# Transformer stack with latent attention, gated memory, token mixing and feed-forward

A Trainium2 kernel in raw Bass, and a series of changes to it. Each change is traced through the code, then its result is given.

The kernel carries 256 tokens of 2048 channels through latent attention, a gated memory layer, a mixing layer and a feed-forward part. Weights stream by DMA from the sync queue into four `raw` slots; ScalarE copies each half of kind `w` to `WH` in float32r and VectorE leaves the remainder in `WL`, so that `mul` can add three matmuls per weight tile into a PSUM bank. Most intermediates are slices of one SBUF tensor, `AR`, whose words are reused from phase to phase. Generators such as `proj` yield at every fourth `k`, and `pipe` and `go` interleave them with attention stages. Order across engines comes from `Queue`: `mark` adds one to an engine's semaphore on an instruction, and `wait` holds another queue until that count is reached.

## The inputs

The reference program's inputs, by name, type and shape:

~~~text
x: float32 [1, 256, 2048]
positions: int32 [1, 256]
mla_w_in: float32 [1, 2048, 3136]
mla_q_norm: float32 [1, 512]
mla_w_qb: float32 [1, 512, 3072]
mla_kv_norm: float32 [1, 512]
mla_w_kvb: float32 [1, 512, 4096]
mla_w_out: float32 [1, 2048, 2048]
ml_w_in: float32 [1, 2048, 8208]
ml_conv_w: float32 [1, 4, 2048]
ml_conv_b: float32 [1, 2048]
ml_gate_b: float32 [1, 16]
ml_head_norm: float32 [1, 2048]
ml_w_out: float32 [1, 2048, 2048]
ln_w: float32 [2, 2048]
ln_b: float32 [2, 2048]
w_in_2: float32 [1, 2048, 5400]
w_out_2: float32 [1, 2048, 2048]
norm_mix_2: float32 [1, 2048]
norm_ffn_2: float32 [1, 2048]
q_gain_2: float32 [1, 64]
k_gain_2: float32 [1, 64]
cmp_pos_2: float32 [1, 2, 32, 64]
cmp_w1_2: float32 [1, 2, 2048, 64]
cmp_w2_2: float32 [1, 2, 64, 64]
rel_table_2: float32 [32, 8]
conv_w_2: float32 [1, 3, 512]
sgu_w_2: float32 [1, 8, 128, 128]
sgu_b_2: float32 [1, 8, 128]
group_gain_2: float32 [1, 2048]
w_ffn_gate_2: float32 [1, 2048, 5632]
w_ffn_up_2: float32 [1, 2048, 5632]
w_ffn_down_2: float32 [1, 5632, 2048]
~~~

## The kernel

This version passes the check below. Parts that the changes do not touch are left out, as marked.

~~~python
from contextlib import ExitStack
import numpy as np
import concourse.bass as bass
from concourse import mybir
F32 = mybir.dt.float32
I32 = mybir.dt.int32
FR = mybir.dt.float32r
ALU = mybir.AluOpType
ACT = mybir.ActivationFunctionType
AX = mybir.AxisListType.X
T = 256
DM = 2048
NEG = -1.0e30
EPS = 1e-6
ALPHA = 4.0 ** 0.25
HCOLS = 1024
NRAW = 4
NW = 4
DEFER = 3
LAG = 1
FFN_HALF = 22
KO = 4
def tile_order(n_blocks, nk, ko):
    order = [(b, k) for k in range(nk) for b in range(ko)]
    return order + [(b, k) for b in range(ko, n_blocks) for k in range(nk)]
def weight_tiles():
    tiles = []
    def t_blocks(src, blocks, rows, ko=0, row0=0):
        for b, k in tile_order(len(blocks), rows // 128, ko):
            tiles.append((src, row0 + k * 128, blocks[b], "w"))
    def r(a, n):
        return list(range(a, a + n))
    t_blocks("mla_w_in", [r(128 * b, 128) for b in range(8)] + [r(1024, 64) * 2], DM, KO)
    t_blocks("mla_w_in", [r(1088 + 128 * b, 128) for b in range(16)], DM)
# ... lines 35 to 76 left out
def tile_width(t):
    return 128 if t[3] == "bd" else len(t[2])
# ... lines 79 to 90 left out
def mix_rows():
    rows = []
    for i in range(4):
        rows += list(range(64 * i, 64 * i + 64)) + list(range(64 * (4 + i), 64 * (4 + i) + 64))
    return np.array(list(range(512, 2048)) + rows)
PCOL = {}
# ... lines 97 to 102 left out
NP = _n
CCOL = {}
# ... lines 105 to 110 left out
NC_ = _n
def rel_bucket(n):
    n = np.maximum(n, 0)
    nf = np.maximum(n, 1).astype(np.float32)
    large = 16 + (np.log(nf / np.float32(16)) / np.float32(np.log(64.0)) * np.float32(16)).astype(np.int32)
    return np.where(n < 16, n, np.minimum(large, 31))
def constants():
    c = np.zeros((128, NC_), np.float32)
    def put(name, a):
        a = np.asarray(a, np.float32)
        o, w = CCOL[name]
        c[:a.shape[0], o:o + a.shape[1]] = a
# ... lines 123 to 144 left out
    put("invf", np.tile(f, 4)[:, None])
# ... lines 146 to 148 left out
    put("eps", np.tile([[1e-6, 1e-5, np.pi / 2, 0.0]], (128, 1)))
    return c, late
class Queue:
    def __init__(self, eng, sem):
        self.eng, self.sem, self.n, self.seen = eng, sem, 0, {}
    def wait(self, *toks):
        for t in toks:
            if t is None:
                continue
            if isinstance(t, list):
                self.wait(*t)
                continue
            s, v = t
            if self.seen.get(id(s), 0) < v:
                self.eng.wait_ge(s, v)
                self.seen[id(s)] = v
    def mark(self, ins):
        ins.then_inc(self.sem, 1)
        self.n += 1
        return (self.sem, self.n)
    def last(self):
        return (self.sem, self.n) if self.n else None
class Ahead(dict):
    def __init__(self, work, n):
        super().__init__()
        self.work, self.n, self.made = work, n, 0
    def __getitem__(self, k):
        while self.made <= k + self.n and next(self.work, "end") != "end":
            self.made += 1
        return super().__getitem__(k)
def build(nc, dr, out, dumps):
    with ExitStack() as ctx:
        def sem(name):
            return ctx.enter_context(nc.semaphore(name))
        top = [nc.sbuf_base + 31 & ~31]
        def sb(name, cols, dt=F32, at=None):
            if at is None:
                at = top[0]
                top[0] += -(-4 * cols // 32) * 32
            return nc.alloc_sbuf_tensor_at(name, [128, cols], dt, offset=at)
# ... lines 189 to 193 left out
        X = sb("X", 4096)
        xh0 = top[0]
        XH = sb("XH", 4096, FR)
        xl0 = top[0]
        XL = sb("XL", 4096, FR)
        raw = sb("raw", NRAW * 2 * HCOLS)
        WH = sb("WH", NW * HCOLS, FR)
        WL = sb("WL", NW * HCOLS, FR)
# ... lines 202 to 204 left out
        AR = sb("AR", 21504, at=a0_)
        def ar(o, n):
            return AR[:, o:o + n]
        def ar_r(name, o, n):
            return sb(name, n, FR, at=a0_ + 4 * o)
        bank = [ctx.enter_context(nc.psum_tensor(f"bank{i}", [128, 512], F32)) for i in range(8)]
        PE = Queue(nc.tensor, sem("s_pe"))
        DV = Queue(nc.vector, sem("s_dve"))
        AC = Queue(nc.scalar, sem("s_act"))
        SP = Queue(nc.sync, sem("s_sp"))
# ... lines 215 to 223 left out
        def V_(name, *a, w=(), **k):
            DV.wait(*w)
            return DV.mark(vec[name](*a, **k))
        def V(name, *a, w=(), **k):
            DV.wait(DV.last())
            return V_(name, *a, w=w, **k)
        def A_(out_, in_, func, w=(), **k):
            AC.wait(*w)
            return AC.mark(nc.scalar.activation(out_, in_, func, **k))
        def A(out_, in_, func, w=(), **k):
            AC.wait(AC.last())
            return A_(out_, in_, func, w=w, **k)
        def mm(o, lhsT, rhs, start, stop):
            return nc.tensor.matmul(o, lhsT, rhs, start=start, stop=stop)
        def P(name, rows=128):
            o, w = PCOL[name]
            return pv[0:rows, o:o + w]
        def C(name, rows=128):
            o, w = CCOL[name]
            return cst[0:rows, o:o + w]
        def blk(t, i, n=1):
            return t[:, i * T:(i + n) * T]
        def prev(d, i):
            return d[i] if i >= 0 else None
        def pipe(n, stages, filler=None, pieces=0, at=(0,)):
            slots, k, done = (n + len(stages) - 1) * len(at), 0, 0
            for step in range(n + len(stages) - 1):
                for s in range(len(stages) - 1, -1, -1):
                    if s in at:
                        k += 1
                        go(filler, pieces * k // slots - done)
                        done = pieces * k // slots
                    if 0 <= step - s < n:
                        stages[s](step - s)
        def then(*gens):
            for g in gens:
                yield from g
        def go(gen, n=None):
            while gen is not None and (n is None or n > 0):
                if next(gen, "end") == "end":
                    return
                n = None if n is None else n - 1
        tiles = weight_tiles()
        places, kinds = pack_tiles(tiles)
        n_units = len(kinds) // 2
        last_tile = {}
        for i, (hf, c) in enumerate(places):
            last_tile[hf] = i
        split_no, n_ = {}, 0
        for hf, kd in enumerate(kinds):
            if kd == "w":
                split_no[hf] = n_
                n_ += 1
        st = {"tile": 0, "split": 0, "loaded": -1}
        left = {u: [kd != "none" for kd in kinds[2 * u:2 * u + 2]].count(True) for u in range(n_units)}
        freed = {u: [] for u in range(n_units)}
        read_by_pe, split_done, half_split = {}, {}, []
        def raw_half(hf):
            o = (hf // 2 % NRAW) * 2 * HCOLS + (hf % 2) * HCOLS
            return raw[:, o:o + HCOLS]
        def landed(hf):
            u = hf // 2
            return (s_raw[u % NRAW], 16 * (u // NRAW + 1))
        def load(u):
            if u >= NRAW:
                SP.wait(freed[u - NRAW])
            o = (u % NRAW) * 2 * HCOLS
            nc.sync.dma_start(raw[:, o:o + 2 * HCOLS], dr["W"][u]).then_inc(s_raw[u % NRAW], 16)
            st["loaded"] = u
        def raw_read(hf, tok):
            u = hf // 2
            left[u] -= 1
            freed[u].append(tok)
            if left[u] == 0 and u + NRAW < n_units:
                load(u + NRAW)
        def pump():
            while st["split"] < len(kinds):
                hf = st["split"]
                if kinds[hf] != "w":
                    st["split"] += 1
                    continue
                i = split_no[hf]
                if hf // 2 > st["loaded"] or (i >= NW and i - NW + LAG not in read_by_pe):
                    return
                o = (i % NW) * HCOLS
                wh, wl = WH[:, o:o + HCOLS], WL[:, o:o + HCOLS]
                free_ = read_by_pe[i - NW] if i >= NW else None
                t = A_(wh, raw_half(hf), ACT.Copy, w=[landed(hf), free_])
                half_split.append((st["tile"], hf, wh, wl, t, free_))
                st["split"] += 1
        def end_splits(n):
            while half_split and st["tile"] - half_split[0][0] >= n:
                _, hf, wh, wl, t, free_ = half_split.pop(0)
                split_done[hf] = V_("tt", wl, raw_half(hf), wh.bitcast(F32), ALU.subtract, w=[t, landed(hf), free_])
                raw_read(hf, split_done[hf])
        def take():
            i = st["tile"]
            st["tile"] += 1
            hf, c = places[i]
            w = tile_width(tiles[i])
            end_splits(DEFER)
            if kinds[hf] == "w":
                if hf not in split_done:
                    end_splits(0)
                PE.wait(split_done[hf])
                o = (split_no[hf] % NW) * HCOLS + c
                return WH[:, o:o + w], WL[:, o:o + w]
            PE.wait(landed(hf))
            return raw_half(hf)[:, c:c + w]
        def used(ins):
            i = st["tile"] - 1
            hf = places[i][0]
            if last_tile[hf] != i:
                return None
            t = PE.mark(ins)
            if kinds[hf] == "w":
                read_by_pe[split_no[hf]] = t
            else:
                raw_read(hf, t)
            pump()
            return t
        free = {i: None for i in range(8)}
        BIG = [0, 1, 2]
        turn = [0]
        busy = set()
        def freed_by(b, tok):
            free[b] = tok
            busy.discard(b)
        def next_bank():
            b = next(b for i in range(3) if (b := BIG[(turn[0] + i) % len(BIG)]) not in busy)
            turn[0] += 1
            busy.add(b)
            PE.wait(free[b])
            return b
        def mul(o, wt, xh, xl, first, last):
            wh, wl = wt
            o = o[0:wh.shape[1], :]
            mm(o, wh, xh, first, False)
            mm(o, wh, xl, False, False)
            return mm(o, wl, xh, False, last)
        def proj(n_blocks, xh, xl, nk, evac, ko=0, rdy=None, pre=None):
            due = []
            last = {}
            kb = [0, 1, 2, 3]
            at = {}
            for n, k in tile_order(n_blocks, nk, ko):
                if k == 0:
                    if n < ko:
                        at[n] = kb[n]
                        PE.wait(free[kb[n]])
                    else:
                        at[n] = next_bank()
                if rdy is not None:
                    PE.wait(rdy[k])
                wt = take()
                ins = mul(bank[at[n]][:, 0:T], wt, blk(xh, k), blk(xl, k), k == 0, k == nk - 1)
                t = used(ins)
                if k == nk - 1:
                    last[n] = t or PE.mark(ins)
                    if n == ko - 1 and pre is not None:
                        pre()
                    if n >= ko:
                        due.append(n)
                    elif n == ko - 1:
                        for m in range(ko):
                            freed_by(at[m], evac(m, bank[at[m]][:, 0:T], last[m]))
                if due and (due[0] < n and k == 3 or n == n_blocks - 1 and k == nk - 1):
                    while due:
                        m = due.pop(0)
                        freed_by(at[m], evac(m, bank[at[m]][:, 0:T], last[m]))
                if k % 4 == 3:
                    yield
        def proj_tm(n_blocks, xh, xl, nk, width, evac, every=4):
            for n in range(n_blocks):
                bs = [next_bank(), next_bank()]
                for k in range(nk):
                    wh, wl = take()
                    for tb in range(2):
                        o = bank[bs[tb]][:, 0:width]
                        s = slice(k * T + tb * 128, k * T + (tb + 1) * 128)
                        mm(o, xh[:, s], wh, k == 0, False)
                        mm(o, xh[:, s], wl, False, False)
                        ins = mm(o, xl[:, s], wh, False, k == nk - 1)
                    t = used(ins)
                    if k % every == every - 1 and k < nk - 1:
                        yield
                tk = t or PE.mark(ins)
                for tb in range(2):
                    freed_by(bs[tb], evac(n, tb, bank[bs[tb]], tk))
                yield
        ones = C("ones")
        ident = C("ident")
        def total(src, w, n=1, b=4):
            PE.wait(free[b], *w)
            for k in range(n):
                ins = mm(bank[b][:, 0:T], ones, src[:, k * T:(k + 1) * T], k == 0, k == n - 1)
            return PE.mark(ins)
        def rstd(dst, src, n, eps_col, w=()):
            o = CCOL["eps"][0] + eps_col
            rows = dst.shape[0]
            A(dst, src, ACT.Ln, scale=1.0 / n, bias=cst[0:rows, o:o + 1], w=w)
            return A(dst, dst, ACT.Exp, scale=-0.5)
        def halves(src, hi, lo, w=(), scale=None):
            if scale is None:
                t = A_(hi, src, ACT.Copy, w=w)
                return V_("tt", lo, src, hi.bitcast(F32), ALU.subtract, w=[t])
            t = A_(hi, src, ACT.Copy, scale=scale, w=w)
            return V_("stt", lo, src, scale, hi.bitcast(F32), ALU.mult, ALU.subtract, w=[t])
        def scaled_halves(src, gains, rs, hi, lo, t):
            th, out_ = {}, []
            for i in range(5):
                if i < 4:
                    t2 = V_("stt", blk(src, i), blk(src, i), gains[:, i:i + 1], rs, ALU.mult, ALU.mult, w=[t])
                    th[i] = A_(blk(hi, i), blk(src, i), ACT.Copy, w=[t2])
                if i > 0:
                    out_.append(V_("tt", blk(lo, i - 1), blk(src, i - 1), blk(hi, i - 1).bitcast(F32),
                                   ALU.subtract, w=[th[i - 1]]))
            return out_
        dump_n = [0]
        def dump(name, ap):
            if name in dumps:
                nc.scalar.wait_ge(DV.sem, DV.n)
                nc.scalar.wait_ge(AC.sem, AC.n)
                nc.scalar.dma_start(dumps[name], ap).then_inc(s_out, 16)
                dump_n[0] += 1
                nc.scalar.wait_ge(s_out, 16 * dump_n[0])
                t = AC.mark(nc.scalar.activation(small[:, 63:64], cst[:, 0:1], ACT.Copy))
                DV.wait(t)
                PE.wait(t)
        for q in range(4):
            nc.sync.dma_start(X[:, q * 1024:(q + 1) * 1024], dr["x"][:, q * 1024:(q + 1) * 1024]).then_inc(s_x[q], 16)
            if q == 0:
                load(0)
        posi = sb("posi", T, I32, at=a0_ + 4 * 19456)
        for u in range(1, NRAW):
            load(u)
        nc.scalar.dma_start(posi[:, :], dr["pos"][0:1, :].broadcast_to([128, T])).then_inc(s_pos, 16)
        nc.scalar.dma_start(pv[:, :], dr["pv"][:, :]).then_inc(s_pv, 16)
        nc.scalar.dma_start(cst[:, :], dr["cst"][:, :]).then_inc(s_cst, 16)
        t_cst, t_pv = (s_cst, 16), (s_pv, 16)
        rdy = {}
        for q in range(4):
            s = slice(q * 1024, (q + 1) * 1024)
            t = halves(X[:, s], XH[:, s], XL[:, s], w=[(s_x[q], 16)])
            if q == 0:
                pump()
                end_splits(0)
            for k in range(4 * q, 4 * q + 4):
                rdy[k] = t
        Vt, Z = ar(0, 4096), ar(4096, 4096)
        CH, CL, KH, KL = (ar_r(n, 8192 + 1024 * i, 1024) for i, n in enumerate(("CH", "CL", "KH", "KL")))
        qr = [ar(12288, 1024), ar(13312, 1024)]
        krm = ar(14336, 2048)
        cos, sin = ar(16384, 256), ar(16640, 256)
        Pm = [ar(o, 384) for o in (16896, 17280, 19712, 20096)]
        PT = [ar(17664 + 384 * i, 384) for i in range(2)]
        gt = [ar(18432 + 256 * i, 256) for i in range(2)]
        rt = [ar(18944 + 256 * i, 256) for i in range(2)]
        posf, ang, tmp = ar(19712, 256), ar(19968, 256), ar(20224, 256)
        rsx, rsy = ar(20480, 256), ar(20736, 256)
        ko_ = ar(20992, 512)
        qn = sb("QN", 4096, at=xh0)
        kn = sb("KN", 4096, at=xl0)
        cq, ckv, sqc, krT, kr12 = ar(0, 1024), ar(1024, 1024), ar(2048, 1024), AR[0:64, 3072:3328], ar(3328, 512)
        def ev_c(n, ps, tk):
            if n == 8:
                return V_("copy", krT, ps[0:64, :], w=[tk])
            return V_("copy", (cq if n < 4 else ckv)[:, n % 4 * T:(n % 4 + 1) * T], ps, w=[tk])
        cp_ = proj(9, XH, XL, 16, ev_c, ko=KO, rdy=rdy)
        go(cp_, 20)
        DV.wait(t_cst, t_pv)
# ... lines 495 to 519 left out
        def ev_zm(n, ps, tk):
            if raw_z[0] == n:
                raw_z[0] += 1
                return A_(blk(Z, n), ps, ACT.Copy, w=[tk])
            return A_(blk(Z, n), ps, ACT.Silu, w=[tk])
# ... lines 525 to 590 left out
        def st_scores(h):
            while h // 4 not in t_grp:
                go(gen, 1)
            S = bank[3 + h % 2]
# ... lines 595 to 604 left out
        def st_max(h):
            S, m = bank[3 + h % 2], mx[h % 2]
            V_("red", m[:, 0:1], S[:, 0:128], AX, ALU.max, w=[tk_s[h], prev(tk_e, h - 2)])
            V_("red", m[:, 1:2], S[:, 128:384], AX, ALU.max)
            tk_n[h] = V("ts", m, m, -sc, None, ALU.mult)
        def st_exp(h):
            S, m = bank[3 + h % 2], mx[h % 2]
            A_(Pm[h % 4][:, 0:128], S[:, 0:128], ACT.Exp, scale=sc, bias=m[:, 0:1], accum_out=ss[h % 2][:, 0:1],
               w=[tk_n[h], prev(tk_t, h - 4), prev(tk_r, h - 2)])
            tk_e[h] = A_(Pm[h % 4][:, 128:384], S[:, 128:384], ACT.Exp, scale=sc, bias=m[:, 1:2],
                         accum_out=ss[h % 2][:, 1:2])
            free[3 + h % 2] = tk_e[h]
        def st_norm(h):
            s, p = ss[h % 2], Pm[h % 4]
            V_("recip", s, s, w=[tk_e[h]])
            V("ts", p[:, 0:128], p[:, 0:128], s[:, 0:1], None, ALU.mult)
            tk_r[h] = V_("ts", p[:, 128:384], p[:, 128:384], s[:, 1:2], None, ALU.mult)
        def st_turn(h):
            b, p = bank[5 + h % 2], Pm[h % 4]
            PE.wait(free[5 + h % 2], tk_r[h])
            for j in range(3):
                ins = nc.tensor.transpose(b[:, 128 * j:128 * j + 128], p[:, 128 * j:128 * j + 128], ident)
            tk_t[h] = PE.mark(ins)
        def st_copy(h):
            tk_c[h] = free[5 + h % 2] = A_(PT[h % 2], bank[5 + h % 2][:, 0:384], ACT.Copy,
                                           w=[tk_t[h], prev(tk_o, h - 2)])
        def st_pv(h):
            PE.wait(tk_c[h], free[7])
            mm(bank[7][:, 0:T], Vt[:, h * 128:(h + 1) * 128], PT[h % 2][:, 0:256], True, False)
            tk_o[h] = PE.mark(mm(bank[7][:, 128:T], Vt[:, 2048 + h * 128:2048 + (h + 1) * 128],
                                 PT[h % 2][:, 256:384], False, True))
        def st_gate(h):
            tk_g[h] = free[7] = V_("tt", gt[h % 2], bank[7][:, 0:T], blk(Z, h), ALU.mult,
                                   w=[tk_o[h], prev(tk_h, h - 2), t_z])
            rdy[h] = halves(gt[h % 2], blk(XH, h), blk(XL, h), w=[tk_g[h], tk_o[h]])
            tk_h[h] = rdy[h]
        nc.scalar.preload_act_table_set("natural_log_exp_and_others")
# ... lines 642 to 646 left out
        def ev_res(D):
            def ev(n, ps, tk):
                t = V_("stt", blk(D, n), blk(X, n), ALPHA, ps, ALU.mult, ALU.add, w=[tk])
                if n == 0:
                    V("copy", acc[:, :], blk(D, 0))
                else:
                    V("tt", acc[:, :], acc[:, :], blk(D, n), ALU.add)
                return t
            return ev
        def layer_norm(layer, D, SQ, gain, after=None):
            tk = total(acc, [DV.last()])
            V("ts", mu[:, :], bank[4][:, 0:T], -1.0 / DM, None, ALU.mult, w=[tk])
            free[4] = DV.last()
            nc.scalar.preload_act_table_set("natural_log_exp_and_others")
            toks = []
            m3_ = mu[:, :].rearrange("p (o t) -> p o t", o=1).broadcast_to([128, 4, T])
            for q in range(4):
                s = slice(q * 1024, (q + 1) * 1024)
                d4 = D[:, s].rearrange("p (c t) -> p c t", c=4)
                t = V_("tt", d4, d4, m3_, ALU.add, w=[DV.last()] if q == 0 else [])
                toks.append(A_(SQ[:, s], D[:, s], ACT.Square, w=[t]))
            t = V_("tt", SQ[:, 2048:3072], SQ[:, 2048:3072], SQ[:, 3072:4096], ALU.add, w=[toks[3]])
            toks[2] = t
            PE.wait(free[4])
            for k in range(12):
                PE.wait(toks[k // 4])
                ins = mm(bank[4][:, 0:T], ones, blk(SQ, k), k == 0, k == 11)
            tk = PE.mark(ins)
            t_r = free[4] = rstd(mu[:, :], bank[4][:, 0:T], DM, 0, w=[tk, DV.last()])
            ow, ob = PCOL["ln_w"][0] + 16 * layer, PCOL["ln_b"][0] + 16 * layer
            AC.wait(PE.last())
            def chunks():
                th = {}
                for k in range(18):
                    if k < 16:
                        t2 = V_("stt", blk(D, k), blk(D, k), pv[:, ow + k:ow + k + 1], mu[:, :], ALU.mult,
                                ALU.mult, w=[t_r])
                        A_(blk(X, k), blk(D, k), ACT.Identity, bias=pv[:, ob + k:ob + k + 1], w=[t2])
                        if gain is None:
                            th[k] = A_(blk(XH, k), blk(D, k), ACT.Identity, bias=pv[:, ob + k:ob + k + 1])
                        else:
                            og = PCOL[gain][0]
                            th[k] = A(blk(XH, k), blk(X, k), ACT.Copy, scale=pv[:, og + k:og + k + 1])
                    j = k - 2
                    if j >= 0:
                        hi = blk(XH, j).bitcast(F32)
                        if gain is None:
                            ready[j] = V_("tt", blk(XL, j), blk(X, j), hi, ALU.subtract, w=[th[j]])
                        else:
                            ready[j] = V_("stt", blk(XL, j), blk(X, j), pv[:, og + j:og + j + 1], hi, ALU.mult,
                                          ALU.subtract, w=[th[j]])
                        if after is not None:
                            after(j, th[j])
                    if k != 1:
                        yield
            ready = Ahead(chunks(), 4)
            return ready
        go(proj(16, XH, XL, 16, ev_res(ar(0, 4096)), ko=KO, rdy=rdy))
        rdy = layer_norm(0, ar(0, 4096), ar(4096, 4096), None)
        QK, Vm, O, HN = ar(0, 4096), ar(4096, 4096), ar(8192, 4096), ar(12288, 4096)
        E8 = AR[0:8, 15360:16384]
        GR = AR[0:8, 20992:21504]
        AC.wait(DV.last())
        nc.scalar.dma_start(E8, dr["late"][0:8, 766:1790]).then_inc(s_E, 16)
        ocw, ocb = PCOL["conv_w"][0], PCOL["conv_b"][0]
        def ev_conv(n, ps, tk):
            y = blk(QK, n)
            cw = lambda i: pv[:, ocw + 16 * i + n:ocw + 16 * i + n + 1]
            V_("ts", y, ps, cw(3), pv[:, ocb + n:ocb + n + 1], ALU.mult, ALU.add, w=[tk])
            for s in (1, 2, 3):
                t = V("stt", y[:, s:T], ps[:, 0:T - s], cw(3 - s), y[:, s:T], ALU.mult, ALU.add)
            A_(y, y, ACT.Silu, w=[t])
            return t
# ... lines 720 to 723 left out
        def ev_gates(n, ps, tk):
            V_("ts", ip, ps[0:8, :], pv[0:8, oib:oib + 1], None, ALU.add, w=[tk])
            return V_("ts", fp, ps[32:40, :], pv[0:8, ofb:ofb + 1], None, ALU.add)
# ... lines 727 to 759 left out
        mC = C("mC")
        def m0(h):
            PE.wait(free[3], t_gr, (s_E, 16))
            t0[h] = PE.mark(mm(bank[3][:, 0:512], E8[:, 128 * h:128 * (h + 1)], GR, True, True))
        def m1(h):
            D = Dt[h % 2]
# ... lines 766 to 774 left out
            free[3] = t4[h]
        def m3(h):
            t3[h] = free[4] = V_("stt", At[h % 2], bank[4][:, 0:384], dk, Dt[h % 2], ALU.mult, ALU.mult,
                                 w=[t1[h], t4[h], prev(t5, h - 2)])
        def m4(h):
            N, a = bank[5 + h % 2], At[h % 2]
            PE.wait(t3[h], free[5 + h % 2], free[7])
# ... lines 782 to 786 left out
            t5[h] = PE.mark(mm(bank[7][:, 128:T], ones, a[:, 256:384], False, True))
        def m5(h):
            r, hv = rcp[h % 2], HN[:, 512 * h:512 * (h + 1)]
            V_("tt", r, bank[7][:, 0:T], cap[h % 4], ALU.max, w=[t5[h]])
            t6[h] = free[7] = V("stt", r, bank[7][:, 0:T], -1.0, r, ALU.mult, ALU.max)
            V("recip", r, r)
            free[5 + h % 2] = V("tt", hv.rearrange("p (c t) -> p c t", c=2),
                                bank[5 + h % 2][:, :].rearrange("p (c t) -> p c t", c=2),
                                r.rearrange("p (o t) -> p o t", o=1).broadcast_to([128, 2, T]), ALU.mult)
            t7[h] = A_(sqh[h % 2], hv, ACT.Square, w=[DV.last(), prev(t8, h - 2)])
        def m6(h):
            PE.wait(t7[h], free[2])
            mm(bank[2][:, 0:T], ones, sqh[h % 2][:, 0:T], True, False)
            t8[h] = PE.mark(mm(bank[2][:, 0:T], ones, sqh[h % 2][:, T:2 * T], False, True))
        def m7(h):
            t = free[2] = rstd(rsh[h % 2], bank[2][:, 0:T], 256, 0, w=[t8[h], DV.last()])
            on = PCOL["head_norm"][0] + 2 * h
            for c in range(2):
                hb = HN[:, 512 * h + c * T:512 * h + (c + 1) * T]
                V_("stt", hb, hb, pv[:, on + c:on + c + 1], rsh[h % 2], ALU.mult, ALU.mult, w=[t])
        def ev_o(n, ps, tk):
            o, e = blk(O, n), eo[n % 2]
            A_(e, ps, ACT.Abs, w=[tk, prev(t_eo, n - 2)])
            r = A_(o, ps, ACT.Copy)
            A(e, e, ACT.Exp, scale=-1.0)
            t = A(e, e, ACT.Ln, bias=ones[:, 0:1])
            t_eo[n] = V_("stt", o, o, 0.0, e, ALU.min, ALU.subtract, w=[t])
            if n % 4 == 3 and n > 4:
                end_o(n - 7)
            return r
        def end_o(n):
            A_(O[:, n * T:(n + 4) * T], O[:, n * T:(n + 4) * T], ACT.Exp, w=[t_eo[n + 3]])
        eo, t_eo = [mu, acc], {}
        BIG[:] = [0, 1]
        op_ = proj(16, XH, XL, 16, ev_o)
        DV.wait(PE.last())
        pipe(8, [m0, m1, m3, m4, m5, m6, m7], op_, 64, (0, 1, 3, 5))
        go(op_)
        end_o(12)
        BIG[:] = [0, 1, 2]
        dump("HN", HN)
        dump("O", O)
        HH, HL = ar_r("HH", 0, 4096), ar_r("HL", 4096, 4096)
        ez = [ar(16384 + 256 * i, 256) for i in range(3)]
        hz = [ar(17152 + 256 * i, 256) for i in range(3)]
        rdy, tq = {}, {}
        def ev_z(n, ps, tk):
            e, h_ = ez[n % 3], hz[n % 3]
            r = A_(e, ps, ACT.Silu, w=[tk, prev(tq, n - 3)])
            tq[n] = V_("tt", e, e, blk(O, n), ALU.mult, w=[r])
            t = V("tt", h_, e, blk(HN, n), ALU.mult)
# ... lines 838 to 844 left out
        MIX = ar(0, 4096)
        QZ, RAW, BT, VSW, DVt, DQ, DK = (ar(4096, 2048), ar(6144, 2048), ar(8192, 2048), ar(10240, 512),
                                         ar(10752, 1024), ar(11776, 2048), ar(13824, 1024))
        WK = 14848
# ... lines 849 to 852 left out
        SQ2, SQ3, t_sq, t_rs = ar(12288, 1024), ar(13312, 1024), {}, {}
        def squares(j, tok):
            if j % 4 < 3:
                return
# ... lines 857 to 876 left out
        BR = ar(WK, 2048)
        def band_out():
            AC.wait(t_rs[0])
            nc.scalar.dma_start(hot[0:32, :], dr["late"][:, 0:766]).then_inc(s_oh, 16)
            PE.wait((s_oh, 16), free[5])
            tk = PE.mark(mm(bank[5][0:8, 0:383], P("table", 32), hot[0:32, 0:383], True, True))
            t = free[5] = V("tt", rv, bank[5][0:8, 0:383], hot[0:8, 383:766], ALU.add, w=[tk, (s_oh, 16)])
            SP.wait(t)
            nc.sync.dma_start(dr["rv"][:, :], rv).then_inc(s_rv, 16)
        def band_in():
            SP.wait((s_rv, 16))
            DV.wait((s_rv, 16))
            band = bass.AP(dr["rv"].tensor, 0, [[1, 128], [383, 8], [1, 256]])
            nc.sync.dma_start(BR.rearrange("p (h k) -> p h k", h=8), band).then_inc(s_bt, 16)
        def band_turn():
            PE.wait((s_bt, 16))
            for i in range(4):
# ... lines 894 to 896 left out
                free[b] = V_("copy", BT[:, 512 * i:512 * (i + 1)], bank[b][:, :], w=[tk])
        p1_ = proj(8, XH, XL, 16, lambda n, ps, tk: V_("tt", blk(RAW, n), ps, rsP, ALU.mult, w=[tk]),
                   ko=KO, rdy=rdy, pre=pre_rs)
        go(p1_, 16)
        band_out()
        go(p1_, 8)
        V_("memset", QZ, 0.0)
        band_in()
        go(p1_, 8)
        V_("memset", DQ, 0.0)
        go(p1_)
        PE.wait(t_rs[0], free[7])
        nc.tensor.transpose(bank[7][:, 0:128], rsP[:, 0:128], ident)
        tk = PE.mark(nc.tensor.transpose(bank[7][:, 128:256], rsP[:, 128:256], ident))
        free[7] = t_rst = V("copy", rsT, bank[7][:, 0:256:128], w=[tk])
        AC.wait(t_rst)
        def ev_vsw(n, tb, ps, tk):
            V_("ts", VSW[:, tb * 256:(tb + 1) * 256], ps[:, 0:256], rsT[:, tb:tb + 1], None, ALU.mult, w=[tk])
            return V_("ts", GA[:, tb * 24:(tb + 1) * 24], ps[:, 256:280], rsT[:, tb:tb + 1], None, ALU.mult)
        pvs = proj_tm(1, XH, XL, 16, 280, ev_vsw)
        go(pvs, 2)
        band_turn()
        go(pvs)
        A(GA, GA, ACT.Exp, scale=-1.0, w=[DV.last()])
        V("ts", GA, GA, 1.0, None, ALU.add, w=[AC.last()])
        V("recip", GA, GA)
        gx3 = GX.rearrange("p (h s) -> p h s", s=6)
        ga3 = [GA[:, tb * 24:(tb + 1) * 24].rearrange("p (h s) -> p h s", s=3) for tb in range(2)]
        for tb, c in ((1, 0), (0, 2)):
            for j in range(2):
                V("copy", gx3[:, :, c + j], ga3[tb][:, :, 1 + j])
        V("copy", gx3[:, :, 4], ga3[1][:, :, 0])
        orv = CCOL["rowv"][0]
        V("ts", gx3[:, :, 5], ga3[0][:, :, 0], cst[:, orv:orv + 1], None, ALU.mult)
        obones = C("bones")
        ksn, kwn = blk(RAW, 6), blk(RAW, 7)
        sq6, rs6 = ar(WK + 3072, 512), ar(WK + 3584, 512)
        def ev_d(n, ps, tk):
            if n >= 4:
                return V_("tt", DK[:, (n - 4) * T:(n - 3) * T], ps, rsP, ALU.mult, w=[tk])
            for half in range(2):
                sl = slice(64 * half, 64 * half + 64)
                h = 2 * n + half
                r = V_("tt", DQ[sl, h * T:(h + 1) * T], ps[sl, :], rsP[sl, :], ALU.mult, w=[tk])
            return r
        tk_cmp = {}
        def d_and_cmp():
            g = proj(8, XH, XL, 16, ev_d)
            for b in range(8):
                for _ in range(4):
                    next(g)
                    yield
                PE.wait(t_zb, free[3])
                i = b // 4
                for l in range(8 * b % 32, 8 * b % 32 + 8):
                    ins = mm(bank[3][:, 16 * i:16 * i + 15], take(), zb[i][:, 15 * l:15 * l + 15], l == 0, l == 31)
                    tu = used(ins)
                tk_cmp[b] = tu or PE.mark(ins)
            go(g)
        dp = d_and_cmp()
        tt_ = None
        go(dp, 1)
        zb = [ar(WK + 2048, 480), ar(WK + 2560, 480)]
        for i in range(2):
            src = blk(RAW, 4 + i)
            win = bass.AP(src.tensor, src.offset, [list(src.ap[0]), [1, 32], [16, 15]])
            opos = PCOL["cmp_pos"][0] + 32 * i
            posb = pv[:, opos:opos + 32].rearrange("p (l o) -> p l o", o=1).broadcast_to([128, 32, 15])
            V("tt", zb[i].rearrange("p (l n) -> p l n", l=32), win, posb, ALU.add, w=[PE.last()])
        t_zb = DV.last()
        for pr in (0, 2, 6):
            t = A(sq6, RAW[:, pr * T:(pr + 2) * T], ACT.Square, w=[tt_, DV.last()])
            go(dp, 3)
            PE.wait(t, free[7])
            tt_ = PE.mark(mm(bank[7][:, :], obones, sq6, True, True))
            t = free[7] = rstd(rs6, bank[7][:, :], 64, 0, w=[tt_, DV.last()])
            go(dp, 3)
            for j in range(2):
                n = pr + j
                src = blk(RAW, n)
                if n < 4:
                    og = PCOL["q_gain"][0]
                    for g in range(2):
                        sl = slice(64 * g, 64 * g + 64)
                        V_("stt", QZ[sl, (n + 4 * g) * T:(n + 4 * g + 1) * T], src[sl, :], pv[sl, og:og + 1],
                           rs6[sl, j * T:(j + 1) * T], ALU.mult, ALU.mult, w=[t])
                else:
# ... lines 984 to 1011 left out
        def ev_u(n, ps, tk):
            return V_("tt", U_[:, n * T:(n + 1) * T], ps, rsP, ALU.mult, w=[tk])
        def ev_cv(n, tb, ps, tk):
            return A_(CV[:, tb * 512:(tb + 1) * 512], ps[:, :], ACT.Copy, scale=rsT[:, tb:tb + 1], w=[tk])
        def spatial_gating():
# ... lines 1017 to 1044 left out
            for j in range(4):
# ... lines 1046 to 1053 left out
                d3 = m.rearrange("p (c q) -> p c q", c=2)
                for half in range(2):
                    sl = slice(64 * half, 64 * half + 64)
                    bias = sgb[sl, 128 * j:128 * (j + 1)].rearrange("p (o q) -> p o q", o=1)
                    free[b] = V_("tt", d3[sl], ps3[sl, :, 128 * half:128 * half + 128],
                                 bias.broadcast_to([64, 2, 128]), ALU.add, w=[tk])
                freed_by(b, free[b])
                V("tt", m, m, U_[:, j * T:(j + 1) * T], ALU.mult)
                go(bp, 1)
                yield
        bg, ztmp = RAW[:, 0:1024], blk(RAW, 4)
        o2 = PCOL["conv2"][0]
        def ev_b(n, ps, tk):
            j = n % 4
# ... lines 1068 to 1073 left out
            V("tt", ztmp, ztmp, y, ALU.mult)
            cw = lambda i: pv[:, o2 + 4 * i + j:o2 + 4 * i + j + 1]
            V("ts", y, ztmp, cw(2), None, ALU.mult)
            V("stt", y[:, 1:T], ztmp[:, 0:T - 1], cw(1), y[:, 1:T], ALU.mult, ALU.add)
# ... lines 1078 to 1082 left out
        def gating_projections():
            yield from proj(4, XH, XL, 16, ev_u)
            yield from proj_tm(1, XH, XL, 16, 512, ev_cv, 1)
            while next(bp, "end") != "end":
                yield
# ... lines 1088 to 1093 left out
        def d0(h):
            S = bank[3 + h % 2]
            PE.wait(free[3 + h % 2], t_d)
            q, k = blk(DQ, h), blk(DK, h // 2)
            mm(S[:, 0:256], k[:, 0:128], q, True, True)
            g1[h] = PE.mark(mm(S[:, 256:384], k[:, 128:256], q[:, 128:256], True, True))
# ... lines 1100 to 1105 left out
        def d2(h):
            z, e, l = zA[h % 4], eA[h % 2], lA[h % 4]
            V_("stt", e, z, 0.0, e, ALU.max, ALU.add, w=[g2[h]])
            V("tt", z, z, e, ALU.subtract)
            g3[h] = V_("stt", l, e, -1.0, mS, ALU.mult, ALU.mult, w=[prev(g5, h - 4)])
# ... lines 1111 to 1116 left out
        def d4(h):
            z, a = zA[h % 4], lA[h % 4]
            free[5] = V_("tt", z, z, bank[5][:, 0:384], ALU.add, w=[g4[h]])
            t = A_(a, z, ACT.Exp, w=[DV.last()])
            g6[h] = V_("tt", a, a, mS, ALU.mult, w=[t])
# ... lines 1122 to 1128 left out
        def d6(h):
            sl = slice(64 * (h % 2), 64 * (h % 2) + 64)
            free[6 + h % 2] = V_("copy", MIX[sl, (8 + h // 2) * T:(9 + h // 2) * T], bank[6 + h % 2][sl, 0:256],
                                 w=[g5[h]])
# ... lines 1133 to 1139 left out
        SX = [ar(WK + 1024 * i, 512) for i in range(4)]
        SY = [ar(WK + 1024 * i + 512, 256) for i in range(4)]
        SC = [ar(WK + 1024 * i + 768, 32) for i in range(4)]
        PA = [ar(11776 + 768 * i, 768) for i in range(2)]
        PC = [AR[0:15, 13824 + 256 * i:13824 + 256 * (i + 1)] for i in range(2)]
# ... lines 1145 to 1147 left out
        def seg(h):
            i = h % 4
            return [SX[i][:, 0:256], SX[i][:, 256:512], SY[i][:, 0:128], SY[i][:, 128:256],
                    SC[i][:, 0:15], SC[i][:, 16:23]]
# ... lines 1152 to 1179 left out
        def a2(h):
            i = h % 4
            for s, ap in enumerate(seg(h)):
                n3[h] = A_(ap, ap, ACT.Exp, bias=nm[i][:, s:s + 1], accum_out=sm[i][:, s:s + 1], w=[n2[h]])
# ... lines 1184 to 1224 left out
        def group_norm(g):
            og = PCOL["group_gain"][0]
            sq = U_ if g < 3 else CV
            ac_, rs_ = ar(10752 + 512 * (g % 2), 256), ar(11008 + 512 * (g % 2), 256)
            b = next_bank() if g < 3 else 4
            if g < 3:
                t = A_(sq, MIX[:, g * 1024:(g + 1) * 1024], ACT.Square, w=[DV.last(), PE.last()])
                t = V_("red", ac_, sq.rearrange("p (c t) -> p t c", c=4), AX, ALU.add, w=[t])
                yield
                tk = total(ac_, [t], 1, b)
            else:
                tk = total(sq, [gn3[j] for j in range(4)], 4, b)
            t = rstd(rs_, bank[b][:, 0:T], 512, 0, w=[tk, DV.last()])
            freed_by(b, t)
            q = slice(g * 1024, (g + 1) * 1024)
            for i, t in enumerate(scaled_halves(MIX[:, q], pv[:, og + 4 * g:og + 4 * g + 4], rs_, XH[:, q],
                                                XL[:, q], t)):
                rdy[4 * g + i] = t
            yield
        FH, FL = ar_r("FH", 11264, 4096), ar_r("FL", 15360, 4096)
        sqx = [ar(19456 + 256 * i, 256) for i in range(2)]
        rsF = ar(21248, 256)
        onf = PCOL["norm_ffn"][0]
        tsx, rdf = {}, {}
        def ev_x3(n, ps, tk):
            r = V_("tt", blk(X, n), blk(X, n), ps, ALU.add, w=[tk])
            A_(sqx[n % 2], blk(X, n), ACT.Square, w=[r, prev(tsx, n - 2)])
            t = AC.last()
            rdf[n] = halves(blk(X, n), blk(FH, n), blk(FL, n), scale=pv[:, onf + n:onf + n + 1])
            if n == 0:
                tsx[n] = V("copy", acc[:, :], sqx[0], w=[t])
# ... lines 1256 to 1278 left out
        def pre_rf():
            tk = total(acc, [tsx[15]])
            free[4] = t = rstd(rsF, bank[4][:, 0:T], DM, 0, w=[tk])
            DV.wait(t)
            nc.scalar.preload_act_table(ACT.Silu)
        NB = FFN_HALF
        AH, AL = ar_r("AH", 0, NB * T), ar_r("AL", NB * T, NB * T)
# ... lines 1286 to 1302 left out
        OUT = ar(11264, 4096)
# ... lines 1304 to 1325 left out
def pack(inputs):
# ... lines 1327 to 1329 left out
    W = np.zeros((len(kinds) // 2, 128, 2 * HCOLS), np.float32)
# ... lines 1331 to 1348 left out
    def put(name, a):
        o, n = PCOL[name]
        pvec[:a.shape[0], o:o + a.shape[1]] = a
    def fm(a):
        return a.reshape(-1, 128).T
# ... lines 1354 to 1380 left out
DUMPS = {}
def kernel(**inputs):
# ... lines 1383 to 1387 left out
    for name, a in arrays.items():
        dr[name] = nc.dram_tensor("in_" + name, a.shape, I32 if name == "pos" else F32, kind="ExternalInput").ap()
    dr["rv"] = nc.dram_tensor("rv", (8, 383), F32, kind="Internal").ap()
    out = nc.dram_tensor("out_0", (128, 4096), F32, kind="ExternalOutput").ap()
    dumps = {k: nc.dram_tensor("dump_" + k, s, F32, kind="ExternalOutput").ap() for k, s in DUMPS.items()}
# ... lines 1393 to 1397 left out
~~~

## The check

Each version is built for the chip and then run in the instruction-level simulator with its race detector on. The run must end, and the outputs must be finite and agree with the reference within bounds. A version can fail by a data race (a PSUM bank conflict among them), a semaphore race, a deadlock, NaN or inf, wrong values, a read of memory that it has not written, or a refusal by the build. The simulator fills memory that was never written with NaN and refuses most reads of bytes that still belong to an earlier tile.

## Change 1, to the kernel above

This one passes the check and is taken as given; some later changes start from it.

~~~diff
--- before.py
+++ after.py
@@ -16,7 +16,6 @@
 HCOLS = 1024
 NRAW = 4
 NW = 4
-DEFER = 3
 LAG = 1
 FFN_HALF = 22
 KO = 4
@@ -277,7 +276,7 @@
         st = {"tile": 0, "split": 0, "loaded": -1}
         left = {u: [kd != "none" for kd in kinds[2 * u:2 * u + 2]].count(True) for u in range(n_units)}
         freed = {u: [] for u in range(n_units)}
-        read_by_pe, split_done, half_split = {}, {}, []
+        read_by_pe, split_done = {}, {}
         def raw_half(hf):
             o = (hf // 2 % NRAW) * 2 * HCOLS + (hf % 2) * HCOLS
             return raw[:, o:o + HCOLS]
@@ -309,22 +308,15 @@
                 wh, wl = WH[:, o:o + HCOLS], WL[:, o:o + HCOLS]
                 free_ = read_by_pe[i - NW] if i >= NW else None
                 t = A_(wh, raw_half(hf), ACT.Copy, w=[landed(hf), free_])
-                half_split.append((st["tile"], hf, wh, wl, t, free_))
+                split_done[hf] = V_("tt", wl, raw_half(hf), wh.bitcast(F32), ALU.subtract, w=[t, landed(hf), free_])
                 st["split"] += 1
-        def end_splits(n):
-            while half_split and st["tile"] - half_split[0][0] >= n:
-                _, hf, wh, wl, t, free_ = half_split.pop(0)
-                split_done[hf] = V_("tt", wl, raw_half(hf), wh.bitcast(F32), ALU.subtract, w=[t, landed(hf), free_])
                 raw_read(hf, split_done[hf])
         def take():
             i = st["tile"]
             st["tile"] += 1
             hf, c = places[i]
             w = tile_width(tiles[i])
-            end_splits(DEFER)
             if kinds[hf] == "w":
-                if hf not in split_done:
-                    end_splits(0)
                 PE.wait(split_done[hf])
                 o = (split_no[hf] % NW) * HCOLS + c
                 return WH[:, o:o + w], WL[:, o:o + w]
@@ -345,14 +337,9 @@
         free = {i: None for i in range(8)}
         BIG = [0, 1, 2]
         turn = [0]
-        busy = set()
-        def freed_by(b, tok):
-            free[b] = tok
-            busy.discard(b)
         def next_bank():
-            b = next(b for i in range(3) if (b := BIG[(turn[0] + i) % len(BIG)]) not in busy)
+            b = BIG[turn[0] % len(BIG)]
             turn[0] += 1
-            busy.add(b)
             PE.wait(free[b])
             return b
         def mul(o, wt, xh, xl, first, last):
@@ -362,7 +349,6 @@
             mm(o, wh, xl, False, False)
             return mm(o, wl, xh, False, last)
         def proj(n_blocks, xh, xl, nk, evac, ko=0, rdy=None, pre=None):
-            due = []
             last = {}
             kb = [0, 1, 2, 3]
             at = {}
@@ -383,14 +369,10 @@
                     if n == ko - 1 and pre is not None:
                         pre()
                     if n >= ko:
-                        due.append(n)
+                        free[at[n]] = evac(n, bank[at[n]][:, 0:T], last[n])
                     elif n == ko - 1:
                         for m in range(ko):
-                            freed_by(at[m], evac(m, bank[at[m]][:, 0:T], last[m]))
-                if due and (due[0] < n and k == 3 or n == n_blocks - 1 and k == nk - 1):
-                    while due:
-                        m = due.pop(0)
-                        freed_by(at[m], evac(m, bank[at[m]][:, 0:T], last[m]))
+                            free[at[m]] = evac(m, bank[at[m]][:, 0:T], last[m])
                 if k % 4 == 3:
                     yield
         def proj_tm(n_blocks, xh, xl, nk, width, evac, every=4):
@@ -409,7 +391,7 @@
                         yield
                 tk = t or PE.mark(ins)
                 for tb in range(2):
-                    freed_by(bs[tb], evac(n, tb, bank[bs[tb]], tk))
+                    free[bs[tb]] = evac(n, tb, bank[bs[tb]], tk)
                 yield
         ones = C("ones")
         ident = C("ident")
@@ -467,7 +449,6 @@
             t = halves(X[:, s], XH[:, s], XL[:, s], w=[(s_x[q], 16)])
             if q == 0:
                 pump()
-                end_splits(0)
             for k in range(4 * q, 4 * q + 4):
                 rdy[k] = t
         Vt, Z = ar(0, 4096), ar(4096, 4096)
@@ -941,18 +922,14 @@
             return r
         tk_cmp = {}
         def d_and_cmp():
-            g = proj(8, XH, XL, 16, ev_d)
             for b in range(8):
-                for _ in range(4):
-                    next(g)
-                    yield
+                yield from proj(1, XH, XL, 16, lambda n, ps, tk: ev_d(b, ps, tk))
                 PE.wait(t_zb, free[3])
                 i = b // 4
                 for l in range(8 * b % 32, 8 * b % 32 + 8):
                     ins = mm(bank[3][:, 16 * i:16 * i + 15], take(), zb[i][:, 15 * l:15 * l + 15], l == 0, l == 31)
                     tu = used(ins)
                 tk_cmp[b] = tu or PE.mark(ins)
-            go(g)
         dp = d_and_cmp()
         tt_ = None
         go(dp, 1)
@@ -1057,7 +1034,6 @@
                     bias = sgb[sl, 128 * j:128 * (j + 1)].rearrange("p (o q) -> p o q", o=1)
                     free[b] = V_("tt", d3[sl], ps3[sl, :, 128 * half:128 * half + 128],
                                  bias.broadcast_to([64, 2, 128]), ALU.add, w=[tk])
-                freed_by(b, free[b])
                 V("tt", m, m, U_[:, j * T:(j + 1) * T], ALU.mult)
                 go(bp, 1)
                 yield
@@ -1234,8 +1210,7 @@
                 tk = total(ac_, [t], 1, b)
             else:
                 tk = total(sq, [gn3[j] for j in range(4)], 4, b)
-            t = rstd(rs_, bank[b][:, 0:T], 512, 0, w=[tk, DV.last()])
-            freed_by(b, t)
+            t = free[b] = rstd(rs_, bank[b][:, 0:T], 512, 0, w=[tk, DV.last()])
             q = slice(g * 1024, (g + 1) * 1024)
             for i, t in enumerate(scaled_halves(MIX[:, q], pv[:, og + 4 * g:og + 4 * g + 4], rs_, XH[:, q],
                                                 XL[:, q], t)):
~~~

## Change 2, on top of change 1

This one passes the check and is taken as given; some later changes start from it.

~~~diff
--- before.py
+++ after.py
@@ -456,7 +456,7 @@
         qr = [ar(12288, 1024), ar(13312, 1024)]
         krm = ar(14336, 2048)
         cos, sin = ar(16384, 256), ar(16640, 256)
-        Pm = [ar(o, 384) for o in (16896, 17280, 19712, 20096)]
+        Pm = [ar(16896 + 384 * i, 384) for i in range(2)]
         PT = [ar(17664 + 384 * i, 384) for i in range(2)]
         gt = [ar(18432 + 256 * i, 256) for i in range(2)]
         rt = [ar(18944 + 256 * i, 256) for i in range(2)]
@@ -590,18 +590,18 @@
             tk_n[h] = V("ts", m, m, -sc, None, ALU.mult)
         def st_exp(h):
             S, m = bank[3 + h % 2], mx[h % 2]
-            A_(Pm[h % 4][:, 0:128], S[:, 0:128], ACT.Exp, scale=sc, bias=m[:, 0:1], accum_out=ss[h % 2][:, 0:1],
-               w=[tk_n[h], prev(tk_t, h - 4), prev(tk_r, h - 2)])
-            tk_e[h] = A_(Pm[h % 4][:, 128:384], S[:, 128:384], ACT.Exp, scale=sc, bias=m[:, 1:2],
+            A_(Pm[h % 2][:, 0:128], S[:, 0:128], ACT.Exp, scale=sc, bias=m[:, 0:1], accum_out=ss[h % 2][:, 0:1],
+               w=[tk_n[h], prev(tk_t, h - 2), prev(tk_r, h - 2)])
+            tk_e[h] = A_(Pm[h % 2][:, 128:384], S[:, 128:384], ACT.Exp, scale=sc, bias=m[:, 1:2],
                          accum_out=ss[h % 2][:, 1:2])
             free[3 + h % 2] = tk_e[h]
         def st_norm(h):
-            s, p = ss[h % 2], Pm[h % 4]
+            s, p = ss[h % 2], Pm[h % 2]
             V_("recip", s, s, w=[tk_e[h]])
             V("ts", p[:, 0:128], p[:, 0:128], s[:, 0:1], None, ALU.mult)
             tk_r[h] = V_("ts", p[:, 128:384], p[:, 128:384], s[:, 1:2], None, ALU.mult)
         def st_turn(h):
-            b, p = bank[5 + h % 2], Pm[h % 4]
+            b, p = bank[5 + h % 2], Pm[h % 2]
             PE.wait(free[5 + h % 2], tk_r[h])
             for j in range(3):
                 ins = nc.tensor.transpose(b[:, 128 * j:128 * j + 128], p[:, 128 * j:128 * j + 128], ident)
@@ -680,7 +680,7 @@
                             after(j, th[j])
                     if k != 1:
                         yield
-            ready = Ahead(chunks(), 4)
+            ready = Ahead(chunks(), 2)
             return ready
         go(proj(16, XH, XL, 16, ev_res(ar(0, 4096)), ko=KO, rdy=rdy))
         rdy = layer_norm(0, ar(0, 4096), ar(4096, 4096), None)
@@ -786,24 +786,15 @@
                 hb = HN[:, 512 * h + c * T:512 * h + (c + 1) * T]
                 V_("stt", hb, hb, pv[:, on + c:on + c + 1], rsh[h % 2], ALU.mult, ALU.mult, w=[t])
         def ev_o(n, ps, tk):
-            o, e = blk(O, n), eo[n % 2]
-            A_(e, ps, ACT.Abs, w=[tk, prev(t_eo, n - 2)])
-            r = A_(o, ps, ACT.Copy)
-            A(e, e, ACT.Exp, scale=-1.0)
-            t = A(e, e, ACT.Ln, bias=ones[:, 0:1])
-            t_eo[n] = V_("stt", o, o, 0.0, e, ALU.min, ALU.subtract, w=[t])
-            if n % 4 == 3 and n > 4:
-                end_o(n - 7)
-            return r
-        def end_o(n):
-            A_(O[:, n * T:(n + 4) * T], O[:, n * T:(n + 4) * T], ACT.Exp, w=[t_eo[n + 3]])
-        eo, t_eo = [mu, acc], {}
+            t = A_(blk(O, n), ps, ACT.Exp, scale=-1.0, w=[tk])
+            V_("ts", blk(O, n), blk(O, n), 1.0, None, ALU.add, w=[t])
+            V("recip", blk(O, n), blk(O, n))
+            return t
         BIG[:] = [0, 1]
         op_ = proj(16, XH, XL, 16, ev_o)
         DV.wait(PE.last())
-        pipe(8, [m0, m1, m3, m4, m5, m6, m7], op_, 64, (0, 1, 3, 5))
+        pipe(8, [m0, m1, m3, m4, m5, m6, m7], op_, 64, (0, 1, 4, 6))
         go(op_)
-        end_o(12)
         BIG[:] = [0, 1, 2]
         dump("HN", HN)
         dump("O", O)
@@ -912,6 +903,16 @@
         obones = C("bones")
         ksn, kwn = blk(RAW, 6), blk(RAW, 7)
         sq6, rs6 = ar(WK + 3072, 512), ar(WK + 3584, 512)
+        V("memset", QZ, 0.0)
+        V("memset", DQ, 0.0, w=[(s_rv, 16), PE.last()])
+        zb = [ar(WK + 2048, 480), ar(WK + 2560, 480)]
+        for i in range(2):
+            src = blk(RAW, 4 + i)
+            win = bass.AP(src.tensor, src.offset, [list(src.ap[0]), [1, 32], [16, 15]])
+            opos = PCOL["cmp_pos"][0] + 32 * i
+            posb = pv[:, opos:opos + 32].rearrange("p (l o) -> p l o", o=1).broadcast_to([128, 32, 15])
+            V("tt", zb[i].rearrange("p (l n) -> p l n", l=32), win, posb, ALU.add, w=[PE.last()])
+        t_zb = DV.last()
         def ev_d(n, ps, tk):
             if n >= 4:
                 return V_("tt", DK[:, (n - 4) * T:(n - 3) * T], ps, rsP, ALU.mult, w=[tk])
@@ -932,15 +933,6 @@
                 tk_cmp[b] = tu or PE.mark(ins)
         dp = d_and_cmp()
         tt_ = None
-        go(dp, 1)
-        zb = [ar(WK + 2048, 480), ar(WK + 2560, 480)]
-        for i in range(2):
-            src = blk(RAW, 4 + i)
-            win = bass.AP(src.tensor, src.offset, [list(src.ap[0]), [1, 32], [16, 15]])
-            opos = PCOL["cmp_pos"][0] + 32 * i
-            posb = pv[:, opos:opos + 32].rearrange("p (l o) -> p l o", o=1).broadcast_to([128, 32, 15])
-            V("tt", zb[i].rearrange("p (l n) -> p l n", l=32), win, posb, ALU.add, w=[PE.last()])
-        t_zb = DV.last()
         for pr in (0, 2, 6):
             t = A(sq6, RAW[:, pr * T:(pr + 2) * T], ACT.Square, w=[tt_, DV.last()])
             go(dp, 3)
~~~

## Change 3, on top of change 2

~~~diff
--- before.py
+++ after.py
@@ -456,7 +456,7 @@
         qr = [ar(12288, 1024), ar(13312, 1024)]
         krm = ar(14336, 2048)
         cos, sin = ar(16384, 256), ar(16640, 256)
-        Pm = [ar(16896 + 384 * i, 384) for i in range(2)]
+        Pm = [ar(o, 384) for o in (16896, 17280, 19712, 20096)]
         PT = [ar(17664 + 384 * i, 384) for i in range(2)]
         gt = [ar(18432 + 256 * i, 256) for i in range(2)]
         rt = [ar(18944 + 256 * i, 256) for i in range(2)]
@@ -872,10 +872,7 @@
         go(p1_, 16)
         band_out()
         go(p1_, 8)
-        V_("memset", QZ, 0.0)
         band_in()
-        go(p1_, 8)
-        V_("memset", DQ, 0.0)
         go(p1_)
         PE.wait(t_rs[0], free[7])
         nc.tensor.transpose(bank[7][:, 0:128], rsP[:, 0:128], ident)
~~~

The change lists four `Pm` offsets again while the stages keep indexing by `h % 2`, and removes the two `V_` memsets of `QZ` and `DQ` between the `p1_` pieces. Two things are to be checked: whether the `Pm` slots in use are disjoint from live neighbours in `AR`, and whether `QZ` and `DQ` are fully zeroed before their half-partition writes and first reads.

The stages printed with `Pm` index it by `h % 2`, so they use entries 0 and 1. These start at words 16896 and 17280, exactly the two values of `16896 + 384 * i`. `sin` ends at 16895 and `PT` begins at 17664, so the slots touch neither neighbour. Entries 2 and 3 name words over `posf`, `ang` and `tmp`, but `ar` only returns a slice and those indices are not reached.

`V("memset", QZ, 0.0)` and `V("memset", DQ, 0.0, w=[(s_rv, 16), PE.last()])` stay where the version it starts from has them. Each clears 128 partitions by 2048 words, all eight blocks of 256. The half-partition writes of `QZ` stand in `for pr in (0, 2, 6):`, and those of `DQ` in `ev_d`, which runs first through `go(dp, 3)` in that loop.

Both `zb` additions use `V`, which waits for `DV.last()`, a count that includes the `DQ` memset; that memset had itself waited for the one of `QZ`. Every half write, and every read ordered behind one, therefore finds zeros in the other 64 partitions.

Verdict: it passes the check.

Result: the version passed the check.

## Change 4, on top of change 2

~~~diff
--- before.py
+++ after.py
@@ -16,6 +16,7 @@
 HCOLS = 1024
 NRAW = 4
 NW = 4
+DEFER = 3
 LAG = 1
 FFN_HALF = 22
 KO = 4
@@ -276,7 +277,7 @@
         st = {"tile": 0, "split": 0, "loaded": -1}
         left = {u: [kd != "none" for kd in kinds[2 * u:2 * u + 2]].count(True) for u in range(n_units)}
         freed = {u: [] for u in range(n_units)}
-        read_by_pe, split_done = {}, {}
+        read_by_pe, split_done, half_split = {}, {}, []
         def raw_half(hf):
             o = (hf // 2 % NRAW) * 2 * HCOLS + (hf % 2) * HCOLS
             return raw[:, o:o + HCOLS]
@@ -872,10 +873,7 @@
         go(p1_, 16)
         band_out()
         go(p1_, 8)
-        V_("memset", QZ, 0.0)
         band_in()
-        go(p1_, 8)
-        V_("memset", DQ, 0.0)
         go(p1_)
         PE.wait(t_rs[0], free[7])
         nc.tensor.transpose(bank[7][:, 0:128], rsP[:, 0:128], ident)
~~~

The change defines `DEFER` and an empty `half_split` list, and removes the two `V_` memsets of `QZ` and `DQ` issued between the `p1_` pieces. Two things are to be checked: whether every split still reaches `split_done` and `raw_read` with `half_split` present, and whether a memset of `QZ` and of `DQ` still precedes the half-partition writes and all reads.

In the version it starts from, `pump` issues the copy to `wh`, then assigns `split_done[hf] = V_("tt", wl, ...)`, then calls `raw_read(hf, split_done[hf])`, all in one pass for each half of kind `w`. `take` waits with `PE.wait(split_done[hf])`. `pump`, `take` and `used` mention neither `DEFER` nor `half_split`, and nothing is appended to that list. `left[u]` still falls by one per half and `load(u + NRAW)` still follows at zero, so the weight path is unchanged.

The later `V("memset", QZ, 0.0)` and `V("memset", DQ, 0.0, w=[(s_rv, 16), PE.last()])` remain. `ev_vsw` has by then made VectorE wait for the last matmul of `pvs`; matmuls complete in program order, as the Trainium skill's TensorE page states, so earlier matmuls are done with the words under `QZ`.

`dp = d_and_cmp()` is created after both memsets and runs nothing before `go(dp, 3)`. The two `zb` operations between them wait for `DV.last()`. The writes to `DQ[sl, ...]` and `QZ[sl, ...]` thus follow finished memsets, and `d0` reads zeros on the 64 rows that `ev_d` leaves alone.

Verdict: it passes the check.

Result: the version passed the check.

## Change 5, on top of change 1

~~~diff
--- before.py
+++ after.py
@@ -881,10 +881,7 @@
         go(p1_, 16)
         band_out()
         go(p1_, 8)
-        V_("memset", QZ, 0.0)
         band_in()
-        go(p1_, 8)
-        V_("memset", DQ, 0.0)
         go(p1_)
         PE.wait(t_rs[0], free[7])
         nc.tensor.transpose(bank[7][:, 0:128], rsP[:, 0:128], ident)
~~~

The change removes the two `V_` memsets of `QZ` and `DQ` and joins the `p1_` pieces around the one of `DQ` into one `go(p1_)` after `band_in`. Two things are to be checked: whether every partition half of `QZ` and `DQ` that a matmul reads holds its intended value, and whether later `DQ` writes stay ordered after the `rv` transfer that signals `s_rv`.

The write to `QZ[sl, (n + 4 * g) * T:(n + 4 * g + 1) * T]` fills rows 0 to 63 of blocks 0 to 3 and rows 64 to 127 of blocks 4 to 7. `ev_d` likewise fills 64 rows of each `DQ` block. The removed memsets supplied the other 64 rows. `QZ = ar(4096, 2048)` lies over the first half of `HL = ar_r("HL", 4096, 4096)`, so its unfilled rows still belong to `HL`.

A score matmul that contracts a `QZ` block over all 128 partitions, as `d0` does with `blk(DQ, h)`, reads those rows through `AR`, and the simulator refuses it. Without that refusal, stale `HL` values would enter the scores. `DQ` has a second fault: its unfilled rows hold what earlier phases left there; `O`, `HN`, `SQ2` and `SQ3` each cover some of its words. Those are slices of `AR` itself, so a read of their data is accepted and would show only in the output comparison, which the refused read forestalls.

`band_in` keeps `DV.wait((s_rv, 16))`, and every `ev_d` write comes later on that queue. The order after the `rv` transfer holds.

Verdict: it reads memory that it has not written, or goes out of bounds.

Result: the version read memory that it had not written, or went out of bounds.

~~~text
RuntimeError: Attempt to read data for sbuf tensor AR_59 (id: 16) accessed memory that's potentially conflicting with
  - HL_8061 (line 187, 
~~~
